# A change to a kernel

A Trainium2 kernel in Tile for eight cores. Each change is traced through the code before it is run; then its result is given, and at the end why.

## The inputs

From the reference program:

~~~python
D_MODEL = 1024
BATCH = 1
SEQ = 1024
DEPTH = 1
HEAD_DIM = 64
DILATIONS = (1, 4, 16)
KEYS_PER_QUERY = 128
WINDOWS = tuple(KEYS_PER_QUERY * d for d in DILATIONS)
N_GROUPS = len(DILATIONS)
HEADS_PER_GROUP = 4
ATT_HEADS = N_GROUPS * HEADS_PER_GROUP
ATT_WIDTH = ATT_HEADS * HEAD_DIM
ATT_OUT_WIDTH = HEADS_PER_GROUP * HEAD_DIM
QUERY_BLOCK = 64
N_BUCKETS = 32
MAX_DISTANCE = WINDOWS[-1]
RWKV_HEADS = D_MODEL // HEAD_DIM
RWKV_WIDTH = RWKV_HEADS * HEAD_DIM
DECAY_LORA = 64
ICLR_LORA = 64
GATE_LORA = 128
RWKV_COLS = 3 * RWKV_WIDTH + DECAY_LORA + ICLR_LORA + GATE_LORA
N_BRANCHES = 2
IN_COLS = 3 * ATT_WIDTH + RWKV_COLS + N_BRANCHES * D_MODEL
D_FF = 4 * D_MODEL
NORM_EPS = 1e-6
LN_X_EPS = 64e-5
L2_EPS = 1e-12
kernel_name = "hybrid_dilated_attn_rwkv7_gated_block"
_drawn_inputs = setup_float32
def setup_float32(seed: int = 0) -> dict:
    key = jax.random.key(0)
    ks = jax.random.split(key, 32)
    L = DEPTH
    nrm = lambda k, shape, scale: jax.random.normal(k, shape, jnp.float32) * scale
    gain = lambda k, shape: 1.0 + 0.05 * jax.random.normal(k, shape, jnp.float32)
    return {
        "x": nrm(ks[0], (BATCH, SEQ, D_MODEL), 1.0),
        "rel_bias": nrm(ks[1], (N_BUCKETS, ATT_HEADS), 0.2),
        "norm_mix_pre": gain(ks[2], (L, D_MODEL)),
        "norm_mix_post": gain(ks[3], (L, D_MODEL)),
        "norm_ffn_pre": gain(ks[4], (L, D_MODEL)),
        "norm_ffn_post": gain(ks[5], (L, D_MODEL)),
        "w_in": nrm(ks[6], (L, D_MODEL, IN_COLS), D_MODEL ** -0.5),
        "b_gate": nrm(ks[7], (L, N_BRANCHES * D_MODEL), 0.02),
        "shift_mu": jax.random.uniform(ks[8], (L, RWKV_COLS), jnp.float32),
        "w0": jax.random.uniform(ks[9], (L, RWKV_WIDTH), jnp.float32, -6.0, 1.0),
        "w_w2": nrm(ks[10], (L, DECAY_LORA, RWKV_WIDTH), 0.1 * DECAY_LORA ** -0.5),
        "a0": nrm(ks[11], (L, RWKV_WIDTH), 0.1),
        "w_a2": nrm(ks[12], (L, ICLR_LORA, RWKV_WIDTH), 0.5 * ICLR_LORA ** -0.5),
        "w_g2": nrm(ks[13], (L, GATE_LORA, RWKV_WIDTH), GATE_LORA ** -0.5),
        "k_k": 0.85 + 0.05 * jax.random.normal(ks[14], (L, RWKV_WIDTH), jnp.float32),
        "k_a": gain(ks[15], (L, RWKV_WIDTH)),
        "r_k": nrm(ks[16], (L, RWKV_HEADS, HEAD_DIM), 0.1),
        "ln_x_w": gain(ks[17], (L, RWKV_WIDTH)),
        "ln_x_b": nrm(ks[18], (L, RWKV_WIDTH), 0.02),
        "w_att_branch": nrm(ks[19], (L, ATT_OUT_WIDTH, D_MODEL), ATT_OUT_WIDTH ** -0.5),
        "w_rwkv_branch": nrm(ks[20], (L, RWKV_WIDTH, D_MODEL), RWKV_WIDTH ** -0.5),
        "w_out": nrm(ks[21], (L, D_MODEL, D_MODEL), D_MODEL ** -0.5),
        "w_ffn1": nrm(ks[22], (L, D_MODEL, D_FF), D_MODEL ** -0.5),
        "w_ffn2": nrm(ks[23], (L, D_FF, D_MODEL), D_FF ** -0.5),
    }
def setup_float32(seed=0):
    import zlib
    import numpy as np
    out = dict(_drawn_inputs(seed))
    spreads = {}
    factors = {'b_gate': 8.0, 'w_w2': 8.0, 'ln_x_b': 4.038}
    for name, (base, spread) in spreads.items():
        noise = np.random.default_rng([zlib.crc32(name.encode()), seed]).standard_normal(out[name].shape)
        drawn = base * np.exp(spread * noise) if base else spread * noise
        out[name] = __import__('jax').numpy.asarray(drawn.astype(out[name].dtype))
    for name, factor in factors.items():
        out[name] = (out[name] * factor).astype(out[name].dtype)
    return out
def setup_inputs():
    return {k: jnp.asarray(v).astype(jnp.bfloat16) for k, v in setup_float32(0).items()}
~~~

## The kernel

This version passes the check below. Parts that the changes do not touch are left out, as marked.

~~~python
import math
import ml_dtypes
import numpy as np
import concourse.bass as bass
from concourse import mybir
BF = mybir.dt.bfloat16
F32 = mybir.dt.float32
ACTF = mybir.ActivationFunctionType
ALU = mybir.AluOpType
AX = mybir.AxisListType
GROUPS = [list(range(8))]
C8 = ("core_a", "core_b", "hbm")
# ... lines 13 to 31 left out
def _consts():
    i = np.arange(128)
    r, c = i[:, None] % 64, np.arange(64)[None, :]
    ident = np.eye(128, dtype=np.float32)
# ... lines 36 to 39 left out
    same = (i[:, None] // 64) == (i[None, :] // 64)
# ... lines 41 to 74 left out
def kernel(tc, ins, outs):
    nc = tc.nc
    pe, act, dve, pool, sp = nc.tensor, nc.scalar, nc.vector, nc.gpsimd, nc.sync
    PS = bass.MemoryType.PSUM
    pid = nc.partition_id()
    hh = pid // 2
    par = pid % 2
    c_const = nc.inline_tensor(_consts(), name="kconst")
# ... lines 83 to 85 left out
    with ExitStack() as ctx:
        cp = ctx.enter_context(tc.tile_pool(name="const", bufs=1))
        wp = ctx.enter_context(tc.tile_pool(name="wbig", bufs=5, side="right"))
        psa = ctx.enter_context(tc.tile_pool(name="psa", bufs=2, space=PS))
        psb = ctx.enter_context(tc.tile_pool(name="psb", bufs=4, space=PS))
        def A():
            return psa.tile([128, 1024], F32, name="pa", tag="pa")
        def B(dt=F32):
            return psb.tile([128, 512] if dt is F32 else [128, 1024], dt, name="pb", tag="pb")
        p2 = ctx.enter_context(ExitStack())
        pp = p2.enter_context(tc.tile_pool(name="rw", bufs=1))
        p1 = ctx.enter_context(ExitStack())
        xp = p1.enter_context(tc.tile_pool(name="proj", bufs=1, side="right"))
        p0 = ExitStack()
        x0 = p0.enter_context(tc.tile_pool(name="xload", bufs=1))
# ... lines 101 to 108 left out
        warm = cp.tile([128, 128], BF, name="warm")
        pool.memset(warm[:], 0.0)
        mhalf = cp.tile([128, 16], F32, name="mhalf")
        pool.memset(mhalf[:], -0.5)
        pw = cp.tile([128, 1], F32, name="pw")
        pool.memset(pw[:], 1.0)
        pool.tensor_tensor(pw[:], pw[:], mhalf[:, 0:1], ALU.pow)
        wps = psb.tile([128, 512], F32, name="pb", tag="pb")
        for _ in range(48):
            pe.matmul(wps[:, 0:128], warm[:], warm[:], start=True, stop=True)
        lnb10 = cp.tile([128, 1], F32, name="lnb10")
        pool.memset(lnb10[:], 10.0 * math.log(2.0))
        rstm = pp.tile([128, 512], BF, name="rstm")
        pool.memset(rstm[:], 1.0)
        pool.memset(rstm[:].rearrange("p (c t) -> p c t", t=64)[:, :, 0:1], 0.0)
        EL = pp.tile([128, 16, 66], BF, name="EL")
        pool.memset(EL[:, :, 0:1], 1.0)
# ... lines 126 to 139 stand in the diff
        sp.dma_start(out=prow[7:8, :], in_=ins["k_k"][:, :])
        sp.dma_start(out=prow[8:9, :], in_=ins["k_a"][:, :])
# ... lines 142 to 148 stand in the diff
            sp.dma_start(out=relb[0:32, g:g + 1], in_=ins["rel_bias"][:, bass.ds(hh + 4 * g, 1)])
        oh = [x0.tile([33, 1024], BF, name="oh0", tag="oh", bufs=1), x0.tile([33, 1024], BF, name="oh1", tag="oh1", bufs=1)]
# ... lines 151 to 164 stand in the diff
        m_lower, m_l1t, m_first_t, m_upneg, m_upinc = (K(i) for i in range(5))
        m_lvl = {2: K(5), 4: K(6), 8: K(7), 16: K(8), 32: K(9)}
        id64 = K(10)
        hind = cst[:, NCC - 8:NCC - 6]
        svec_bf = cst[:, NCC - 6:NCC - 4]
        wlo2 = cp.tile([128, 128], BF, name="wlo2")
        sp.dma_start(out=wlo2[0:64, :], in_=ins["w_w2"][0, :, :])
        sp.dma_start(out=wlo2[64:128, :], in_=ins["w_a2"][0, :, :])
        wg2 = cp.tile([128, 128], BF, name="wg2")
        sp.dma_start(out=wg2[:], in_=ins["w_g2"][0, :, :])
        wg = xp.tile([128, 8, 256], BF, name="wg")
        sp.dma_start(out=wg[:], in_=w_in[0, :, bass.ds(pid * 256 + GC, 256)].rearrange("(k p) c -> p k c", p=128))
        AORD = [(0, 0), (0, 1), (0, 2), (1, 1), (1, 2), (1, 0), (2, 1), (2, 2), (2, 0)]
        wa = xp.tile([128, 8, 576], BF, name="wa")
        for j, (s, g) in enumerate(AORD):
            sp.dma_start(out=wa[:, :, j * 64:(j + 1) * 64],
                         in_=w_in[0, :, bass.ds(hh * 64 + (s * 12 + g * 4) * 64, 64)].rearrange("(k p) c -> p k c", p=128))
        lnwb = cp.tile([128, 2, 128], BF, name="lnwb")
        sp.dma_start(out=lnwb[:, 0], in_=ins["ln_x_w"][0:1, :].broadcast_to([128, 128]))
        sp.dma_start(out=lnwb[:, 1], in_=ins["ln_x_b"][0:1, :].broadcast_to([128, 128]))
        lnw, lnb = lnwb[:, 0], lnwb[:, 1]
        def wtile(pl, src, kk):
            t = pl.tile([128, kk, 4096 // kk], BF, name="wb", tag="wb")
            sp.dma_start(out=t[:], in_=src.rearrange("(k p) c -> p k c", p=128))
            return t
        wsrc = [(ins["w_rwkv_branch"][0, j * 512:(j + 1) * 512, :], 4) for j in range(2)]
        wsrc += [(ins["w_out"][0, j * 512:(j + 1) * 512, :], 4) for j in range(2)]
        wsrc += [(ins["w_ffn1"][0, :, j * 512:(j + 1) * 512], 8) for j in range(8)]
        wsrc += [(ins["w_ffn2"][0, j * 512:(j + 1) * 512, :], 4) for j in range(8)]
        wts = []
# ... lines 195 to 201 stand in the diff
            pool.tensor_scalar(dst, src, 1.0 / 1024, eps, ALU.mult, ALU.add)
            pool.tensor_tensor(dst, dst, mhalf[:, 0:n], ALU.pow)
        hT = xp.tile([128, 8, 1024], BF, name="hT")
        diag = x0.tile([128, 8, 128], BF, name="diag")
        for n in range(8):
            jk = A()
            if n % 2 == 0:
                act.activation(jk[:], xt[n][:], ACTF.Square, accum_out=ssq[:, n:n + 1])
            else:
# ... lines 211 to 216 stand in the diff
        dve.tensor_copy(par_t[:], pt[:, 0:28])
        omu = cp.tile([128, 5], F32, name="omu")
        dve.tensor_scalar(omu[:], par_t[:, 0:5], -1.0, 1.0, ALU.mult, ALU.add)
        hb = cp.tile([128, 2], F32, name="hb")
        dve.tensor_scalar(hb[:], par_t[:, 5:7], 0.5, None, ALU.mult)
        hbg = cp.tile([128, 2], F32, name="hbg")
        dve.tensor_scalar(hbg[:], par_t[:, 26:28], 0.5, None, ALU.mult)
        kac = cp.tile([128, 2], F32, name="kac")
        dve.tensor_scalar(kac[:, 1:2], par_t[:, 8:9], 0.5, None, ALU.mult)
        dve.tensor_scalar(kac[:, 0:1], par_t[:, 8:9], -0.5, 1.0, ALU.mult, ALU.add)
        for i, parts in enumerate((((0, 0, 512), (0, 512, 512)), ((0, 0, 256), (1, 256, 256), (1, 512, 128), (2, 640, 384)))):
            ps = A()
            for g, o, w in parts:
                pe.matmul(ps[0:1, o:o + w], relb[:, g:g + 1], oh[i][:, o:o + w], start=True, stop=True)
# ... lines 231 to 247 stand in the diff
        def bt0_load(r, a):
            t = pp.tile([128, 640], BF, name="bt0", tag="bt0", bufs=4)
            n0 = 512 + 128 * a
            sp.dma_start(out=t[:, 0:n0], in_=bass.AP(bias_dram, 131 - 128 * a - 2 * r, [[4, 128], [1, n0]]))
            return t
        for a in range(2):
            n1 = 128 + 128 * a
            t = pp.tile([128, 2, n1], BF, name=f"bt12_{a}")
            for g in (1, 2):
                off = LVEC[0] + (g - 1) * LVEC[1] + 128 - 128 * a
# ... lines 258 to 263 stand in the diff
        dve.tensor_copy(svec[:], svec_bf)
        lsend = pp.tile([128, 2, 128], BF, name="lsend")
        ps = B()
        for j in range(2):
            for k in range(8):
                pe.matmul(ps[:, j * 128:(j + 1) * 128], wl[:, k, j * 128:(j + 1) * 128], hT[:, k, bass.ds(pid * 128, 128)], start=(k == 0), stop=(k == 7))
        dve.tensor_copy(lsend[:].rearrange("p a b -> p (a b)"), ps[:, 0:256])
        lrec = [pp.tile([128, 8, 128], BF, name=f"lrec{j}") for j in range(2)]
        AG = dict(repeat="R p f -> S p R f")
        coll((lrec[0][:], lsend[:, 0], AG), (lrec[1][:], lsend[:, 1], AG))
        HT = [slice(0, 512), slice(512, 1024)]
        def shift(src, mi, out, hf):
            t = HT[hf]
            o = out if out.shape[1] == 512 else out[:, t]
            f1 = pp.tile([128, 512], BF, name="f1", tag="f1", bufs=4)
            act.activation(f1[:], src[:, t], ACTF.Copy, scale=omu[:, mi:mi + 1])
            if hf == 0:
                dve.scalar_tensor_tensor(o[:, 1:512], src[:, 0:511], par_t[:, mi:mi + 1], f1[:, 1:512], ALU.mult, ALU.add)
                pool.tensor_copy(o[:, 0:1], f1[:, 0:1])
            else:
                dve.scalar_tensor_tensor(o, src[:, 511:1023], par_t[:, mi:mi + 1], f1[:], ALU.mult, ALU.add)
        def proj(j):
            ps = A()
            for nf in range(2):
                for k in range(8):
                    pe.matmul(ps[:, HT[nf]], wr[:, j, k, :], hT[:, k, HT[nf]], start=(k == 0), stop=(k == 7))
            return ps
        def T2(name):
            return pp.tile([128, 1024], BF, name=name)
# ... lines 293 to 354 stand in the diff
                return ap.rearrange("p (b c t) -> p b c t", c=2, t=64)
            def el(off):
                return EL[:].rearrange("p (b c) t -> p b c t", c=2)[:, bs, :, off:off + 64]
            for c in range(2):
# ... lines 359 to 369 stand in the diff
        def K4(name, shape, dt=BF):
            return p3.tile(shape, dt, name=name, tag="k4", bufs=4)
        H = [slice(0, 64), slice(64, 128)]
        def m2(mask2, n):
            return mask2.rearrange("p (a c) -> p a c", a=1).broadcast_to([128, n, mask2.shape[1]])
        def uv(t, h):
            return t[:].rearrange("p (b h) c -> p b h c", h=2)[:, :, h, :]
        def v3(ap, n):
            return ap.rearrange("p (b c) -> p b c", b=n)
        btl_b = lambda b: btl[:, b * 128:(b + 1) * 128]
        ktl_b = lambda b: ktl[:, b * 128:(b + 1) * 128]
        QB = [range(0, 4), range(4, 8)]
        QS = [slice(0, 4), slice(4, 8)]
        QU = [slice(0, 8), slice(8, 16)]
        Nm, T_, TT_, RB = U("Nm"), U("T_"), U("TT_"), U("RB")
        Bt = K4("Bt", [128, 16, 128])
        KR = K4("KR", [128, 16, 2, 64])
        vt, be, ke = U("vt"), U("be"), U("ke")
        flq = lambda tl, q: tl[:, QU[q], :].rearrange("p b c -> p (b c)")
        for q in range(2):
            psn = [B(), B()]
            for b in QB[q]:
                for h in range(2):
                    for c in range(2):
                        pe.matmul(psn[h][H[c], (b % 4) * 64:(b % 4 + 1) * 64], AR[H[h], b, 0, H[c]], btl_b(b)[H[h], H[c]], start=True, stop=True, skip_group_check=True)
# ... lines 395 to 433 left out
        for lv in (2, 4, 8, 16, 32):
# ... lines 435 to 437 left out
            for q in range(2):
                ps = B()
                for j in range(8):
                    u = q * 8 + j
                    for c in range(2):
                        pe.matmul(ps[H[c], j * 64:(j + 1) * 64], Nm[H[c], u, :], TT_[H[c], u, :], start=True, stop=True, skip_group_check=True)
                dve.tensor_tensor(G[:, QU[q]], v3(ps[:], 8), m2(m_lvl[lv], 8), ALU.mult)
            for q in range(2):
                ps = B()
                if q == 1:
                    pe.matmul(ps[:], ident, flq(TT_, q), start=True, stop=False, skip_group_check=True)
                for j in range(8):
                    u = q * 8 + j
                    for c in range(2):
                        pe.matmul(ps[H[c], j * 64:(j + 1) * 64], T_[H[c], u, :], G[H[c], u, :], start=(q == 0), stop=True, skip_group_check=True)
                if q == 1:
                    act.activation(flq(TTn, q), ps[:], ACTF.Copy)
                else:
                    dve.tensor_tensor(flq(TTn, q), ps[:], flq(TT_, q), ALU.add)
                if Tn is not None:
                    ps = B()
                    pe.matmul(ps[:], ident, flq(T_, q), start=True, stop=False, skip_group_check=True)
                    for j in range(8):
                        u = q * 8 + j
                        for c in range(2):
                            pe.matmul(ps[H[c], j * 64:(j + 1) * 64], G[H[c], u, :], T_[H[c], u, :], start=False, stop=True, skip_group_check=True)
                    act.activation(flq(Tn, q), ps[:], ACTF.Copy)
# ... lines 465 to 470 stand in the diff
        S = U("S")
        pool.memset(S[:, 0, :], 0.0)
        Rp = p3.tile([128, 8, 128], BF, name="Rp", tag="u", bufs=12)
        yi = K4("yi", [128, 8, 2, 64], F32)
        for q in range(2):
            for r in range(2):
                ps = B()
                for j in range(4):
                    u = q * 8 + r * 4 + j
                    for c in range(2):
                        pe.matmul(ps[H[c], j * 128:(j + 1) * 128], TT_[H[c], u, :], Bt[H[c], u, :], start=True, stop=True, skip_group_check=True)
                o = PQ[:, q * 8 + r * 4:q * 8 + r * 4 + 4, :].rearrange("p b c -> p (b c)")
                if r == 0:
                    act.activation(o, ps[:], ACTF.Copy)
                else:
                    dve.tensor_copy(o, ps[:])
            psm = [B(), B()]
            for b in QB[q]:
                col = slice((b % 4) * 64, (b % 4) * 64 + 64)
                for h in range(2):
                    for c in range(2):
                        pe.matmul(psm[c][H[h], col], PQ[H[c], 2 * b + h, 0:64], be[H[c], 2 * b + h, :], start=True, stop=True, skip_group_check=True)
            for c in range(2):
                act.activation(Ms[:].rearrange("p (b c) j -> p b c j", c=2)[:, QS[q], c, :], v3(psm[c][:, 0:256], 4), ACTF.Copy)
# ... lines 495 to 505 left out
        dve.tensor_copy(S[:, 1, :], De[:, 0, :])
        for c in range(1, 15):
            ps = B()
            for h in range(2):
                pe.matmul(ps[H[h], 0:64], Ms[H[h], c, :], S[H[h], c, :], start=True, stop=True, skip_group_check=True)
            dve.scalar_tensor_tensor(De[:, c, :], S[:, c, :], eLC[:, c:c + 1], De[:, c, :], ALU.mult, ALU.add)
            dve.scalar_tensor_tensor(S[:, c + 1, :], ps[:, 0:64], eLC[:, c:c + 1], De[:, c, :], ALU.mult, ALU.add)
        for q in range(2):
            psr = [B(), B()]
            for b in QB[q]:
                col = slice((b % 4) * 64, (b % 4) * 64 + 64)
                for h in range(2):
                    for c in range(2):
                        pe.matmul(psr[c][H[h], col], PQ[H[c], 2 * b + h, 0:64], RB[H[c], 2 * b + h, :], start=True, stop=True, skip_group_check=True)
            for c in range(2):
                dve.tensor_tensor(Rp[:, QS[q], H[c]], v3(psr[c][:, 0:256], 4), AR[:, QS[q], 1, H[c]], ALU.add)
            psy = [B(), B()]
            for b in QB[q]:
                col = slice((b % 4) * 64, (b % 4) * 64 + 64)
                for h in range(2):
                    u = 2 * b + h
                    for c in range(2):
                        pe.matmul(psy[h][H[c], col], RB[H[c], u, :], PQ[H[c], u, 64:128], start=True, stop=False, skip_group_check=True)
                    for c in range(2):
# ... lines 530 to 592 stand in the diff
            ps = A()
            for k in range(8):
                pe.matmul(ps[0:m, 0:512].rearrange("p (r i) -> p r i", r=2), wa[:, k, c0:c0 + m], hown(k)[:, :, :, 0], start=(k == 0), stop=(k == 7))
            t = pp.tile([m, 512], BF, name=name)
            if scale is None:
                dve.tensor_copy(t[:], ps[0:m, 0:512])
            else:
                act.activation(t[:], ps[0:m, 0:512], ACTF.Copy, scale=scale)
            return t
        t1 = attn_proj(0, 128, svec[:, 1:2], "t1")
        t2 = attn_proj(128, 128, svec[:, 0:1], "t2")
        t3 = attn_proj(256, 64, None, "t3")
        ps = A()
        for nf in range(2):
            for k in range(8):
                pe.matmul(ps[0:64, nf * 512:(nf + 1) * 512], wa[:, k, 320:384], hT[:, k, nf * 512:(nf + 1) * 512], start=(k == 0), stop=(k == 7))
        k0 = pp.tile([64, 1024], BF, name="k0")
        dve.tensor_copy(k0[:], ps[0:64, :])
        ps = A()
        for r in range(2):
            for a in range(2):
                for k in range(8):
                    j = r * 2 + a
                    pe.matmul(ps[:, j * 128:(j + 1) * 128], hown(k)[:, r, a * 128:(a + 1) * 128, 0], wa[:, k, 384:512], start=(k == 0), stop=(k == 7))
        v12 = pp.tile([128, 4, 128], BF, name="v12")
        dve.tensor_copy(v12[:].rearrange("p a b -> p (a b)"), ps[:, 0:512])
        for n in range(8):
            for k in range(8):
# ... lines 621 to 626 stand in the diff
        sp.dma_start(out=watt[:], in_=ins["w_att_branch"][0, :, :].rearrange("(h p) c -> p h c", p=64))
        wload(wpb, 4)
        oT = pp.tile([64, 8, 2, 32], BF, name="oT")
        for r in range(2):
# ... lines 631 to 675 stand in the diff
                    elif j < wA // 128:
                        vb = v12[:, r * 2 + j - n0 // 128, 64:128]
                    else:
                        vb = v12[:, r * 2 + j - wA // 128, 0:64]
                    pe.matmul(po[0:64, 0:128], vb, PT[:, j, :], start=(j == 0), stop=(j == nb - 1))
                dve.tensor_copy(oT[:, 4 * a:4 * a + 4, r, :], po[0:64, 0:128].rearrange("p (s i) -> p s i", s=4))
        oall = cp.tile([64, 8, 64], BF, name="oall")
        thg = cp.tile([128, 16, 128], BF, name="thg")
        coll((thg[:].rearrange("p (r j) f -> p r (j f)", j=2), gsend[:].rearrange("p s j f -> p s (j f)"), A2A),
             (oall[:], oT[:].rearrange("p s r i -> p s (r i)"), A2A))
        att_n = cp.tile([64, 4, 128], BF, name="att_n")
# ... lines 687 to 690 left out
        pa = A()
        for m in range(8):
            for h in range(4):
                pe.matmul(pa[:, m * 128:(m + 1) * 128], watt[:, h, m * 128:(m + 1) * 128], att_n[:, h, :], start=(h == 0), stop=(h == 3))
        fl2 = lambda ap: ap.rearrange("p a b -> p (a b)")
        dve.scalar_tensor_tensor(fl2(m0), fl2(thg[:, 0:8]), 1.0, pa[:], ALU.add, ALU.mult)
        coll((rall[:], orw[:].rearrange("p (b h) i -> p b (h i)", h=2), A2A))
        p2.close()
        wp2 = ctx.enter_context(tc.tile_pool(name="wbig2", bufs=9, side="right"))
# ... lines 700 to 708 left out
        for hf in range(2):
# ... lines 710 to 727 left out
        po = A()
# ... lines 729 to 786 left out
        for nf in range(2):
# ... lines 788 to 792 left out
~~~

## The check

Each version is built for the chip and then run in the instruction-level simulator with its race detector on. The run must end, and the outputs must be finite and agree with the reference within bounds. A version can fail by a data race, a semaphore race, a deadlock, NaN or inf, wrong values, a read of memory that it has not written, or a refusal by the build. The simulator fills memory that was never written with NaN and refuses most reads of bytes that still belong to an earlier tile. Tile gives a tile its slot at its first write; tiles of one tag take their slots in the order in which the code first writes them, while other ready work may be reordered; a deadlock over slots is found when the kernel is built.

## Change 1, to the kernel above

~~~diff
--- before.py
+++ after.py
@@ -126,14 +126,17 @@
         NCC = 4 * 128 + 11 * 64 + 8
         cst = cp.tile([128, NCC], BF, name="cst")
         sp.dma_start(out=cst[:, 0:128], in_=c_const[:, 0:128])
+        prow1 = cp.tile([8, 128], BF, name="prow1")
+        pool.dma_start(out=prow1[:], in_=ins["norm_mix_pre"][0, :].rearrange("(a b) -> a b", a=8))
         xt = [x0.tile([128, 1024], BF, name=f"x{n}") for n in range(8)]
         for n in range(8):
             (sp if n % 2 == 0 else act).dma_start(out=xt[n][:], in_=ins["x"][0, n * 128:(n + 1) * 128, :])
+        w_in = ins["w_in"]
+        R0 = 2304
+        GC = R0 + 3328
         prow = cp.tile([28, 128], BF, name="prow")
-        sp.dma_start(out=prow[10:18, :], in_=ins["norm_mix_pre"][0, :].rearrange("(a b) -> a b", a=8))
         mu = ins["shift_mu"]
-        for j in range(3):
-            sp.dma_start(out=prow[j:j + 1, :], in_=mu[0:1, bass.ds(pid * 128 + j * 1024, 128)])
+        sp.dma_start(out=prow[0:3, :], in_=mu[0, 0:3072].rearrange("(a b) -> a b", a=3)[:, bass.ds(pid * 128, 128)])
         sp.dma_start(out=prow[3:5, :], in_=mu[0, 3072:3328].rearrange("(a b) -> a b", a=2))
         sp.dma_start(out=prow[5:6, :], in_=ins["w0"][:, :])
         sp.dma_start(out=prow[6:7, :], in_=ins["a0"][:, :])
@@ -142,7 +145,13 @@
         sp.dma_start(out=prow[9:10, :], in_=ins["r_k"][0, :, :].flatten().rearrange("(a b) -> a b", a=1))
         sp.dma_start(out=prow[18:26, :], in_=ins["norm_ffn_pre"][0, :].rearrange("(a b) -> a b", a=8))
         sp.dma_start(out=prow[26:28, :], in_=ins["b_gate"][0, :].rearrange("(a b) -> a b", a=2))
-        w_in = ins["w_in"]
+        sp.dma_start(out=prow[10:18, :], in_=ins["norm_mix_pre"][0, :].rearrange("(a b) -> a b", a=8))
+        wl = xp.tile([128, 8, 256], BF, name="wl")
+        sp.dma_start(out=wl[:], in_=w_in[0, :, R0 + 3072:R0 + 3328].rearrange("(k p) c -> p k c", p=128))
+        sp.dma_start(out=cst[:, 128:], in_=c_const[:, 128:])
+        wr = xp.tile([128, 3, 8, 128], BF, name="wr")
+        for j in (1, 0, 2):
+            sp.dma_start(out=wr[:, j], in_=w_in[0, :, bass.ds(pid * 128 + R0 + j * 1024, 128)].rearrange("(k p) c -> p k c", p=128))
         relb = cp.tile([33, 3], BF, name="relb")
         pool.memset(relb[32:33, :], 1.0)
         for g in range(3):
@@ -151,14 +160,6 @@
         sp.dma_start(out=oh[0][:, :], in_=c_onehot[:, bass.ds(1 - par, 1024)])
         sp.dma_start(out=oh[1][:, 0:256], in_=c_onehot[:, bass.ds(1025 - par, 256)])
         sp.dma_start(out=oh[1][:, 256:1024], in_=c_onehot[:, 1281:2049])
-        R0 = 2304
-        GC = R0 + 3328
-        wl = xp.tile([128, 8, 256], BF, name="wl")
-        sp.dma_start(out=wl[:], in_=w_in[0, :, R0 + 3072:R0 + 3328].rearrange("(k p) c -> p k c", p=128))
-        sp.dma_start(out=cst[:, 128:], in_=c_const[:, 128:])
-        wr = xp.tile([128, 3, 8, 128], BF, name="wr")
-        for j in (1, 0, 2):
-            sp.dma_start(out=wr[:, j], in_=w_in[0, :, bass.ds(pid * 128 + R0 + j * 1024, 128)].rearrange("(k p) c -> p k c", p=128))
         ident, flip, ones_blk, half_i = (cst[:, i * 128:(i + 1) * 128] for i in range(4))
         def K(i):
             return cst[:, 512 + i * 64:512 + (i + 1) * 64]
@@ -195,7 +196,6 @@
         def wload(pl, n):
             for _ in range(n):
                 wts.append(wtile(pl, *wsrc[len(wts)]))
-        wload(wp, 5)
         ssq = cp.tile([128, 9], F32, name="ssq")
         rst = cp.tile([128, 9], F32, name="rst")
         def rsq(dst, src, n, eps):
@@ -211,6 +211,21 @@
                 dve.scalar_tensor_tensor(jk[:], xt[n][:], 1.0, xt[n][:], ALU.mult, ALU.mult, accum_out=ssq[:, n:n + 1])
             rsq(rst[:, n:n + 1], ssq[:, n:n + 1], 1, 1e-6)
             dve.tensor_scalar(diag[:, n], ident, rst[:, n:n + 1], None, ALU.mult)
+        pt1 = B(BF)
+        pe.transpose(pt1[:, 0:8], prow1[:], ident[0:8, 0:8])
+        gmix = cp.tile([128, 8], F32, name="gmix")
+        dve.tensor_copy(gmix[:], pt1[:, 0:8])
+        def evac_scaled(i, out, in_, scale_ap):
+            if i % 2 == 0:
+                act.activation(out, in_, ACTF.Copy, scale=scale_ap)
+            else:
+                dve.tensor_scalar(out, in_, scale_ap, None, ALU.mult)
+        for hf in range(2):
+            for k in range(8):
+                ps = B()
+                for n in range(4):
+                    pe.matmul(ps[:, n * 128:(n + 1) * 128], xt[hf * 4 + n][:, k * 128:(k + 1) * 128], diag[:, hf * 4 + n], start=True, stop=True)
+                evac_scaled(k, hT[:, k, hf * 512:(hf + 1) * 512], ps[:], gmix[:, k:k + 1])
         pt = B(BF)
         pe.transpose(pt[:, 0:28], prow[:, :], ident[0:28, 0:28])
         par_t = cp.tile([128, 28], F32, name="par_t")
@@ -231,17 +246,6 @@
             bvec = x0.tile([1, 1024], BF, name="bvec", tag="bvec", bufs=2)
             dve.tensor_copy(bvec[:], ps[0:1, :])
             sp.dma_start(out=bias_dram[:, i * 1024:(i + 1) * 1024], in_=bvec[:])
-        def evac_scaled(i, out, in_, scale_ap):
-            if i % 2 == 0:
-                act.activation(out, in_, ACTF.Copy, scale=scale_ap)
-            else:
-                dve.tensor_scalar(out, in_, scale_ap, None, ALU.mult)
-        for hf in range(2):
-            for k in range(8):
-                ps = B()
-                for n in range(4):
-                    pe.matmul(ps[:, n * 128:(n + 1) * 128], xt[hf * 4 + n][:, k * 128:(k + 1) * 128], diag[:, hf * 4 + n], start=True, stop=True)
-                evac_scaled(k, hT[:, k, hf * 512:(hf + 1) * 512], ps[:], par_t[:, 10 + k:11 + k])
         p0.close()
         p3 = p2.enter_context(tc.tile_pool(name="units", bufs=1))
         bt12 = {}
@@ -258,6 +262,7 @@
                 sp.dma_start(out=t[:, g - 1, :], in_=bass.AP(bias_dram, off, [[1, 128], [1, n1]]))
             bt12[a] = t
         bt0s = {(r, a): bt0_load(r, a) for r in range(2) for a in range(2)}
+        wload(wp, 5)
         hrk = cp.tile([128, 2], BF, name="hrk")
         dve.tensor_scalar(hrk[:], hind, par_t[:, 9:10], None, ALU.mult)
         svec = cp.tile([128, 2], F32, name="svec")
@@ -293,62 +298,61 @@
         def tmp(name, dt=BF):
             return pp.tile([128, 512], dt, name=name, tag="tmp" if dt is BF else "tmpf", bufs=12 if dt is BF else 3)
         kx, vx = T2("kx"), T2("vx")
+        lr = [lrec[j][:].rearrange("p r f -> p (r f)") for j in range(2)]
+        hs = range(2)
         kps = proj(1)
+        for hf in hs:
+            shift(kps[:], 1, kx[:], hf)
+        ksq, kkr, kkn, ssc, rs, rx = ([tmp(n, F32 if n == "ssc" else BF) for _ in hs] for n in ("ksq", "kkr", "kkn", "ssc", "rs", "rx"))
+        for hf in hs:
+            act.activation(ksq[hf][:], kx[:, HT[hf]], ACTF.Square, scale=par_t[:, 7:8])
+        for hf in hs:
+            dve.tensor_scalar(kkr[hf][:], kx[:, HT[hf]], par_t[:, 7:8], None, ALU.mult)
         rps = proj(0)
-        kkr, kkn = [None] * 2, [None] * 2
-        lr = [lrec[j][:].rearrange("p r f -> p (r f)") for j in range(2)]
-        for hf in range(2):
-            t = HT[hf]
-            shift(kps[:], 1, kx[:], hf)
-            kkr[hf] = tmp("kkr")
-            dve.tensor_scalar(kkr[hf][:], kx[:, t], par_t[:, 7:8], None, ALU.mult)
-            ksq = tmp("ksq")
-            act.activation(ksq[:], kx[:, t], ACTF.Square, scale=par_t[:, 7:8])
+        for hf in hs:
             ss = B()
-            pe.matmul(ss[:], ones_blk, ksq[:], start=True, stop=True)
-            ssc = tmp("ssc", F32)
-            dve.tensor_scalar(ssc[:], ss[:], 1e-24, None, ALU.max)
-            act.activation(ssc[:], ssc[:], ACTF.Ln, scale=float(2.0 ** 20))
-            rs = tmp("rs")
-            act.activation(rs[:], ssc[:], ACTF.Exp, scale=-0.5, bias=lnb10[:, 0:1])
-            kkn[hf] = tmp("kkn")
-            dve.tensor_tensor(kkn[hf][:], kkr[hf][:], rs[:], ALU.mult)
+            pe.matmul(ss[:], ones_blk, ksq[hf][:], start=True, stop=True)
+            dve.tensor_scalar(ssc[hf][:], ss[:], 1e-24, None, ALU.max)
+        for hf in hs:
+            act.activation(ssc[hf][:], ssc[hf][:], ACTF.Ln, scale=float(2.0 ** 20))
+        for hf in hs:
+            act.activation(rs[hf][:], ssc[hf][:], ACTF.Exp, scale=-0.5, bias=lnb10[:, 0:1])
+        for hf in hs:
+            dve.tensor_tensor(kkn[hf][:], kkr[hf][:], rs[hf][:], ALU.mult)
+        for hf in hs:
+            shift(rps[:], 0, rx[hf][:], hf)
+        fwa, th = ([tmp(n) for _ in hs] for n in ("fwa", "th"))
+        for hf in hs:
+            shift(lr[0], 3, fwa[hf][:], hf)
+            act.activation(th[hf][0:64, :], fwa[hf][0:64, :], ACTF.Tanh)
         AR = pp.tile([128, 8, 2, 128], BF, name="AR")
         EmL, ta, btl, ktl, rk, sg = T2("EmL"), T2("ta"), T2("btl"), T2("ktl"), T2("rk"), T2("sg")
         eLC = pp.tile([128, 16], F32, name="eLC")
         cdec = -0.5 * math.exp(-0.5)
         v8 = lambda ap: ap.rearrange("p (c t) -> p c t", t=64)
-        for hf in range(2):
+        tw, L = ([tmp(n, F32) for _ in hs] for n in ("tw", "L"))
+        for hf in hs:
+            zw = B()
+            pe.matmul(zw[:], wlo2[0:64, :], th[hf][0:64, :], start=True, stop=True)
+            act.activation(tw[hf][:], zw[:], ACTF.Tanh, bias=hb[:, 0:1], scale=0.5)
+            dve.tensor_scalar(tw[hf][:], tw[hf][:], cdec, cdec, ALU.mult, ALU.add)
+            dve.tensor_tensor_scan(L[hf][:], rstm[:], tw[hf][:], 0.0, ALU.mult, ALU.add)
+        for hf in hs:
+            za = B()
+            pe.matmul(za[:], wlo2[64:128, :], fwa[hf][64:128, :], start=True, stop=True)
+            act.activation(ta[:, HT[hf]], za[:], ACTF.Tanh, bias=hb[:, 1:2], scale=0.5)
+        vps = proj(2)
+        for hf in hs:
             t = HT[hf]
             cs8 = slice(hf * 8, hf * 8 + 8)
             bs = slice(hf * 4, hf * 4 + 4)
-            fwa = tmp("fwa")
-            shift(lr[0], 3, fwa[:], hf)
-            th = tmp("th")
-            act.activation(th[0:64, :], fwa[0:64, :], ACTF.Tanh)
-            zw, za = B(), B()
-            pe.matmul(zw[:], wlo2[0:64, :], th[0:64, :], start=True, stop=True)
-            pe.matmul(za[:], wlo2[64:128, :], fwa[64:128, :], start=True, stop=True)
-            tw = tmp("tw", F32)
-            act.activation(tw[:], zw[:], ACTF.Tanh, bias=hb[:, 0:1], scale=0.5)
-            act.activation(ta[:, t], za[:], ACTF.Tanh, bias=hb[:, 1:2], scale=0.5)
-            dve.tensor_scalar(tw[:], tw[:], cdec, cdec, ALU.mult, ALU.add)
-            L = tmp("L", F32)
-            dve.tensor_tensor_scan(L[:], rstm[:], tw[:], 0.0, ALU.mult, ALU.add)
-            L3 = v8(L[:])
+            L3 = v8(L[hf][:])
             act.activation(EL[:, cs8, 1:65], L3, ACTF.Exp)
-            act.activation(EmL[:, t], L[:], ACTF.Exp, scale=-1.0)
+            act.activation(EmL[:, t], L[hf][:], ACTF.Exp, scale=-1.0)
             act.activation(eLC[:, cs8], L3[:, :, 63], ACTF.Exp)
-            rx = tmp("rx")
-            shift(rps[:], 0, rx[:], hf)
-            a05 = tmp("a05")
+            a05, bet, km, k2 = (tmp(n) for n in ("a05", "bet", "km", "k2"))
             dve.tensor_scalar(a05[:], ta[:, t], 0.5, 0.5, ALU.mult, ALU.add)
-            bet = tmp("bet")
             dve.tensor_tensor(bet[:], kkn[hf][:], a05[:], ALU.mult)
-            km = tmp("km")
-            dve.tensor_scalar(km[:], ta[:, t], kac[:, 1:2], kac[:, 0:1], ALU.mult, ALU.add)
-            k2 = tmp("k2")
-            dve.tensor_tensor(k2[:], kx[:, t], km[:], ALU.mult)
             def ar(i):
                 return AR[:, bs, i, :].rearrange("p b (c t) -> p b c t", t=64)
             def b3(ap):
@@ -359,11 +363,12 @@
                 dve.tensor_tensor(ar(0)[:, :, c], b3(kkn[hf][:])[:, :, c], el(0)[:, :, c], ALU.mult)
             dve.tensor_tensor(btl[:, t], bet[:], EmL[:, t], ALU.mult)
             for c in range(2):
-                dve.tensor_tensor(ar(1)[:, :, c], b3(rx[:])[:, :, c], el(1)[:, :, c], ALU.mult)
+                dve.tensor_tensor(ar(1)[:, :, c], b3(rx[hf][:])[:, :, c], el(1)[:, :, c], ALU.mult)
+            dve.tensor_scalar(km[:], ta[:, t], kac[:, 1:2], kac[:, 0:1], ALU.mult, ALU.add)
+            dve.tensor_tensor(k2[:], kx[:, t], km[:], ALU.mult)
             dve.tensor_tensor(ktl[:, t], k2[:], EmL[:, t], ALU.mult)
-            pool.tensor_tensor(rk[:, t], rx[:], k2[:], ALU.mult)
-        vps = proj(2)
-        for hf in range(2):
+            pool.tensor_tensor(rk[:, t], rx[hf][:], k2[:], ALU.mult)
+        for hf in hs:
             shift(vps[:], 2, vx[:], hf)
         def U(name):
             return p3.tile([128, 16, 64], BF, name=name, tag="u", bufs=12)
@@ -465,6 +470,28 @@
             T_, TT_ = Tn, TTn
             if lv in (2, 4):
                 side_work(0 if lv == 2 else 1)
+            if lv == 8:
+                for hf in range(2):
+                    shift(lr[1], 4, sg[:], hf)
+                act.activation(sg[:], sg[:], ACTF.Tanh, scale=0.5)
+                pool.tensor_scalar(sg[:], sg[:], 0.5, 0.5, ALU.mult, ALU.add)
+                bps = B()
+                for b in range(8):
+                    pe.matmul(bps[:, b * 2:b * 2 + 2], rk[:, b * 128:(b + 1) * 128], hrk[:], start=True, stop=True)
+                bon = p3.tile([128, 16], F32, name="bon")
+                dve.tensor_copy(bon[:], bps[:, 0:16])
+                gt, lg, pre = U("gt"), U("lg"), U("pre")
+                pool.tensor_tensor(pre[:], vt[:], bon[:].rearrange("p (u o) -> p u o", o=1).broadcast_to([128, 16, 64]), ALU.mult)
+                r8 = lambda t: t[:].rearrange("p (b h) i -> p b (h i)", h=2)
+                pool.tensor_tensor(r8(pre), r8(pre), m2(lnb, 8), ALU.add)
+                for hf in range(2):
+                    gps = B()
+                    for j in range(4):
+                        b = hf * 4 + j
+                        pe.matmul(gps[:, j * 128:(j + 1) * 128], sg[:, b * 128:(b + 1) * 128], wg2[:], start=True, stop=True)
+                    act.activation(r8(gt)[:, QS[hf], :], v3(gps[:], 4), ACTF.Copy)
+                pool.tensor_tensor(pre[:], pre[:], gt[:], ALU.mult)
+                pool.tensor_tensor(r8(lg), r8(gt), m2(lnw, 8), ALU.mult)
         PQ = K4("PQ", [128, 16, 128])
         Ms = U("Ms")
         De = K4("De", [128, 16, 64], F32)
@@ -530,63 +557,40 @@
                         pe.matmul(psy[h][H[c], col], KR[H[c], u, 1, :], vt[H[c], u, :], start=False, stop=True, skip_group_check=True)
             for h in range(2):
                 act.activation(yi[:, QS[q], h, :], v3(psy[h][:, 0:256], 4), ACTF.Copy)
-        for hf in range(2):
-            shift(lr[1], 4, sg[:], hf)
-        act.activation(sg[:], sg[:], ACTF.Tanh, scale=0.5)
-        pool.tensor_scalar(sg[:], sg[:], 0.5, 0.5, ALU.mult, ALU.add)
-        bps = B()
-        for b in range(8):
-            pe.matmul(bps[:, b * 2:b * 2 + 2], rk[:, b * 128:(b + 1) * 128], hrk[:], start=True, stop=True)
-        bon = p3.tile([128, 16], F32, name="bon")
-        dve.tensor_copy(bon[:], bps[:, 0:16])
-        gt, lg, pre = U("gt"), U("lg"), U("pre")
-        pool.tensor_tensor(pre[:], vt[:], bon[:].rearrange("p (u o) -> p u o", o=1).broadcast_to([128, 16, 64]), ALU.mult)
-        r8 = lambda t: t[:].rearrange("p (b h) i -> p b (h i)", h=2)
-        pool.tensor_tensor(r8(pre), r8(pre), m2(lnb, 8), ALU.add)
-        for hf in range(2):
-            gps = B()
-            for j in range(4):
-                b = hf * 4 + j
-                pe.matmul(gps[:, j * 128:(j + 1) * 128], sg[:, b * 128:(b + 1) * 128], wg2[:], start=True, stop=True)
-            act.activation(r8(gt)[:, QS[hf], :], v3(gps[:], 4), ACTF.Copy)
-        pool.tensor_tensor(pre[:], pre[:], gt[:], ALU.mult)
-        pool.tensor_tensor(r8(lg), r8(gt), m2(lnw, 8), ALU.mult)
         st = p3.tile([128, 16, 6], F32, name="st")
         mv = p3.tile([128, 16, 2], F32, name="mv")
         rr = p3.tile([128, 16], F32, name="rr")
         yn, orw = U("yn"), U("orw")
-        for q in range(2):
-            us = QU[q]
+        nmr = p3.tile([128, 16], F32, name="nmr")
+        for b0, b1 in ((0, 4), (4, 6), (6, 8)):
+            us = slice(2 * b0, 2 * b1)
+            nb_ = b1 - b0
             psy = [B(), B()]
-            for b in QB[q]:
-                for h in range(2):
-                    for c in range(2):
-                        pe.matmul(psy[h][H[c], (b % 4) * 64:(b % 4 + 1) * 64], Rp[H[h], b, H[c]], S[H[h], 2 * b + c, :], start=True, stop=True, skip_group_check=True)
+            for b in range(b0, b1):
+                for h in range(2):
+                    for c in range(2):
+                        pe.matmul(psy[h][H[c], (b - b0) * 64:(b - b0 + 1) * 64], Rp[H[h], b, H[c]], S[H[h], 2 * b + c, :], start=True, stop=True, skip_group_check=True)
             for h in range(2):
-                dve.tensor_tensor(yi[:, QS[q], h, :], yi[:, QS[q], h, :], v3(psy[h][:, 0:256], 4), ALU.add)
-            for b in QB[q]:
+                dve.tensor_tensor(yi[:, b0:b1, h, :], yi[:, b0:b1, h, :], v3(psy[h][:, 0:nb_ * 64], nb_), ALU.add)
+            for b in range(b0, b1):
                 for h in range(2):
                     u = b * 2 + h
                     dve.bn_stats(st[:, u, :], yi[:, b, h, :])
                     dve.bn_aggr(mv[:, u, :], st[:, u, :])
             pool.tensor_scalar(rr[:, us], mv[:, us, 1], 1.0, 64e-5, ALU.mult, ALU.add)
-            pool.tensor_tensor(rr[:, us], rr[:, us], mhalf[:, 0:8], ALU.pow)
-            for b in QB[q]:
+            pool.tensor_tensor(rr[:, us], rr[:, us], mhalf[:, 0:2 * nb_], ALU.pow)
+            dve.scalar_tensor_tensor(nmr[:, us], mv[:, us, 0], -1.0, rr[:, us], ALU.mult, ALU.mult)
+            for b in range(b0, b1):
                 for h in range(2):
                     u = b * 2 + h
-                    dve.tensor_scalar(yn[:, u, :], yi[:, b, h, :], mv[:, u, 0:1], rr[:, u:u + 1], ALU.subtract, ALU.mult)
+                    if h == 0:
+                        dve.tensor_scalar(yn[:, u, :], yi[:, b, h, :], mv[:, u, 0:1], rr[:, u:u + 1], ALU.subtract, ALU.mult)
+                    else:
+                        act.activation(yn[:, u, :], yi[:, b, h, :], ACTF.Identity, scale=rr[:, u:u + 1], bias=nmr[:, u:u + 1])
             dve.tensor_tensor(yn[:, us, :], yn[:, us, :], lg[:, us, :], ALU.mult)
             dve.tensor_tensor(orw[:, us, :], yn[:, us, :], pre[:, us, :], ALU.add)
         A2A = dict(rearrange="R p S f -> S p R f")
         rall = cp.tile([128, 8, 128], BF, name="rall")
-        gsend = pp.tile([128, 8, 2, 128], BF, name="gsend")
-        for j in range(2):
-            ps = A()
-            for nf in range(2):
-                for k in range(8):
-                    pe.matmul(ps[:, nf * 512:(nf + 1) * 512], wg[:, k, j * 128:(j + 1) * 128], hT[:, k, nf * 512:(nf + 1) * 512], start=(k == 0), stop=(k == 7))
-            for nf in range(2):
-                act.activation(gsend[:, nf * 4:nf * 4 + 4, j, :], ps[:, nf * 512:(nf + 1) * 512].rearrange("p (s f) -> p s f", s=4), ACTF.Tanh, scale=0.5, bias=hbg[:, j:j + 1])
         def hown(k):
             return hT[:, k, :].rearrange("p (i r q) -> p r i q", r=2, q=2)[:, :, :, bass.ds(par, 1)]
         def attn_proj(c0, m, scale, name):
@@ -621,6 +625,14 @@
                 pe.matmul(ps[:, 512 + n * 64:512 + (n + 1) * 64], hT[:, k, n * 128:(n + 1) * 128], wa[:, k, 512:576], start=(k == 0), stop=(k == 7))
         v0 = pp.tile([128, 8, 64], BF, name="v0")
         dve.tensor_copy(v0[:].rearrange("p a b -> p (a b)"), ps[:, 512:1024])
+        gsend = pp.tile([128, 8, 2, 128], BF, name="gsend")
+        for j in range(2):
+            ps = A()
+            for nf in range(2):
+                for k in range(8):
+                    pe.matmul(ps[:, nf * 512:(nf + 1) * 512], wg[:, k, j * 128:(j + 1) * 128], hT[:, k, nf * 512:(nf + 1) * 512], start=(k == 0), stop=(k == 7))
+            for nf in range(2):
+                act.activation(gsend[:, nf * 4:nf * 4 + 4, j, :], ps[:, nf * 512:(nf + 1) * 512].rearrange("p (s f) -> p s f", s=4), ACTF.Tanh, scale=0.5, bias=hbg[:, j:j + 1])
         p1.close()
         wpb = ctx.enter_context(tc.tile_pool(name="wbigb", bufs=4, side="right"))
         watt = wpb.tile([64, 4, 1024], BF, name="watt", bufs=1)
@@ -631,45 +643,49 @@
             for a in range(2):
                 n0, n1 = 512 + 128 * a, 128 + 128 * a
                 wA = n0 + n1
-                sA, sB = A(), A()
+                nk = wA + n1
+                nb = nk // 128
+                sA = A()
+                sB = A() if a == 1 else None
+                gb = (sB, 0) if a == 1 else (sA, wA)
                 bt0 = bt0s[r, a]
                 q = slice(r * 256 + a * 128, r * 256 + (a + 1) * 128)
                 kb = 384 * a
+                sb = gb[0][:, gb[1]:gb[1] + n1]
                 pe.matmul(sA[:, 0:512], flip, bt0[:, 0:512], start=True, stop=False, skip_group_check=True)
                 if a == 1:
                     pe.matmul(sA[:, 512:640], flip, bt0[:, 512:640], start=True, stop=False, skip_group_check=True)
                 pe.matmul(sA[:, n0:wA], flip, bt12[a][:, 1, :], start=(a == 0), stop=False, skip_group_check=True)
-                pe.matmul(sB[:, 0:n1], flip, bt12[a][:, 0, :], start=True, stop=False, skip_group_check=True)
+                pe.matmul(sb, flip, bt12[a][:, 0, :], start=(a == 1), stop=False, skip_group_check=True)
                 pe.matmul(sA[:, 0:512], t1[0:64, q], k0[:, kb:kb + 512], start=False, stop=True, skip_group_check=True)
                 if a == 1:
                     pe.matmul(sA[:, 512:640], t1[0:64, q], k0[:, kb + 512:kb + 640], start=False, stop=True, skip_group_check=True)
                 pe.matmul(sA[:, n0:wA], t2[0:64, q], t3[:, r * 256:r * 256 + n1], start=False, stop=True, skip_group_check=True)
-                pe.matmul(sB[:, 0:n1], t1[64:128, q], t2[64:128, r * 256:r * 256 + n1], start=False, stop=True, skip_group_check=True)
+                pe.matmul(sb, t1[64:128, q], t2[64:128, r * 256:r * 256 + n1], start=False, stop=True, skip_group_check=True)
                 mx = pp.tile([128, 4], F32, name="mx", tag="mx", bufs=2)
-                dve.reduce_max(mx[:, 0:1], sA[:, 0:wA], AX.X)
-                dve.reduce_max(mx[:, 1:2], sB[:, 0:n1], AX.X)
-                dve.reduce_max(mx[:, 2:3], mx[:, 0:2], AX.X, negate=True)
                 P = pp.tile([128, 1152], BF, name="P", tag="P", bufs=1)
                 sm = pp.tile([128, 4], F32, name="sm", tag="sm", bufs=2)
-                act.activation(P[:, 0:wA], sA[:, 0:wA], ACTF.Exp, bias=mx[:, 2:3], accum_out=sm[:, 0:1])
-                act.activation(P[:, wA:wA + n1], sB[:, 0:n1], ACTF.Exp, bias=mx[:, 2:3], accum_out=sm[:, 1:2])
-                dve.tensor_tensor(sm[:, 2:3], sm[:, 0:1], sm[:, 1:2], ALU.add)
+                if a == 0:
+                    dve.reduce_max(mx[:, 2:3], sA[:, 0:nk], AX.X, negate=True)
+                    act.activation(P[:, 0:nk], sA[:, 0:nk], ACTF.Exp, bias=mx[:, 2:3], accum_out=sm[:, 2:3])
+                else:
+                    dve.reduce_max(mx[:, 0:1], sA[:, 0:wA], AX.X)
+                    dve.reduce_max(mx[:, 1:2], sb, AX.X)
+                    dve.reduce_max(mx[:, 2:3], mx[:, 0:2], AX.X, negate=True)
+                    act.activation(P[:, 0:wA], sA[:, 0:wA], ACTF.Exp, bias=mx[:, 2:3], accum_out=sm[:, 0:1])
+                    act.activation(P[:, wA:nk], sb, ACTF.Exp, bias=mx[:, 2:3], accum_out=sm[:, 1:2])
+                    dve.tensor_tensor(sm[:, 2:3], sm[:, 0:1], sm[:, 1:2], ALU.add)
                 dve.reciprocal(sm[:, 3:4], sm[:, 2:3])
-                dg = pp.tile([128, 128], BF, name="dg", tag="dg", bufs=2)
-                dve.tensor_scalar(dg[:], ident, sm[:, 3:4], None, ALU.mult)
-                nb = (wA + n1) // 128
-                pA = A()
-                pB = A()
+                dve.tensor_scalar(P[:, 0:nk], P[:, 0:nk], sm[:, 3:4], None, ALU.mult)
                 PT = pp.tile([128, 9, 128], BF, name="PT", tag="PT", bufs=1)
+                pt_ = psa.tile([128, 2048], BF, name="pt", tag="pa")
                 for j in range(nb):
-                    dst = pA[:, j * 128:(j + 1) * 128] if j < 8 else pB[:, 512:640]
-                    pe.matmul(dst, P[:, j * 128:(j + 1) * 128], dg[:], start=True, stop=True)
+                    pe.transpose(pt_[:, j * 128:(j + 1) * 128], P[:, j * 128:(j + 1) * 128], ident)
                 m = min(nb, 8)
-                act.activation(PT[:, 0:m // 2, :].rearrange("p a b -> p (a b)"), pA[:, 0:m // 2 * 128], ACTF.Copy)
-                dve.tensor_copy(PT[:, m // 2:m, :].rearrange("p a b -> p (a b)"), pA[:, m // 2 * 128:m * 128])
+                act.activation(PT[:, 0:m, :].rearrange("p a b -> p (a b)"), pt_[:, 0:m * 128], ACTF.Copy)
                 if nb > 8:
-                    act.activation(PT[:, 8, :], pB[:, 512:640], ACTF.Copy)
-                po = pB
+                    dve.tensor_copy(PT[:, 8, :], pt_[:, 1024:1152])
+                po = sA
                 for j in range(nb):
                     if j < n0 // 128:
                         vb = v0[:, 3 * a + j, :]
~~~

### Trace

1. Hunks in order.
- Loads: new `prow1` (cp, [8,128], Pool queue). The three `mu` row loads become one. `w_in`, `R0`, `GC`, `wl`, `wr` and the second `cst` load move up.
- `wload(wp, 5)` moves after `bt0s`.
- New `pt1`/`gmix`; the hT loop moves before `par_t` and scales by `gmix`.
- RWKV preparation is regrouped by half: tag `tmp` (12 slots), `tmpf` (3), psa `kps`, `rps`, `vps`.
- The `gt`/`lg`/`pre` block moves into the level loop at `lv == 8` (tag `u`, 12 slots).
- The output norm runs over block ranges (0,4), (4,6), (6,8), with new `nmr` and an ACT Identity.
- `gsend` moves after `v0`.
- Attention: at a=0 the third score block goes into `sA` instead of `sB`; P is normalised in place; bf16 transposes go into `pt_`; `po = sA`.

2. Loads. `mu[0, 0:3072]` seen as three rows, sliced at `pid * 128`, gives offsets a*1024 + pid*128, the same three rows as the old loop. `w_in`, `R0` and `GC` are bound before `wl`, `wr` and `wg`. `prow[10:18]` is still written, so the 28-row transpose reads no unwritten row.

3. `gmix`. `prow1` is written by its DMA and `ident` by the first `cst` DMA. The transpose `pt1[:, 0:8]` is bf16 to bf16 with an even count. The value equals the old `par_t[:, 10:18]`. hT reads `xt` and `diag` before `p0.close()`. Closed by `dve.tensor_copy(gmix[:], pt1[:, 0:8])`.

4. Could `tmpf` with 3 slots deadlock? First writes run ssc0, ssc1, tw0, L0, tw1, L1. ssc0 and ssc1 end at the `rs` Exp; tw0 ends at its scan. When L1 is written, L0, tw1 and L1 are live: three. It fits.

5. Tag `tmp`: ksq, kkr, rs, kkn and rx take ten slots, and fwa0 and th0 make twelve. fwa1 and th1 need two slots back; ksq0 and ksq1 are finished after the `ss` matmuls, earlier in the code. In the last loop kkn and rx (four) plus a05, bet, km and k2 per half stay at or below twelve, because fwa, th, kkr and rs have ended. Slots come from a free pool, so kkn1 need not be displaced by bet1.

6. psa: kps ends with the kx shifts and rps with the rx shifts, both before `vps = proj(2)`. `rx[hf][:]` has width 512, so `shift` writes it whole. `k2` is written before `ktl` and `rk` read it.

7. Tag `u` at lv 8. After the level, Nm, RB, vt, be, ke, T_ and TT_ are seven live tiles; pre, gt and lg make ten. At lv 16, G, TTn and Tn would make thirteen, but gt ends at `pool.tensor_tensor(r8(lg), r8(gt), m2(lnw, 8), ALU.mult)`, which depends on nothing in lv 16. Twelve fit. lv 32 has no Tn and reaches eleven. Lines 395 to 433 and 435 to 437 are left out; the printed names fit.

8. Inputs of the moved block: `rk`, `hrk`, `lr[1]`, `wg2`, `lnw` and `lnb` all have earlier writers; `vt` is named before the loop, though its writer is in lines left out. `sg` is written by both shifts, then Tanh.

9. Output norm. Ranges give `us` of 0:8, 8:12 and 12:16; `mhalf[:, 0:2 * nb_]` is 8, 4, 4 wide. ACT computes yi*rr + nmr with nmr = -mean*rr, equal to the DVE form. Row halves `Rp[H[h]]` write separate tiles `psy[h]`. Sound. `gsend` still precedes `p1.close()`, so `wg` and `hT` are live.

10. Attention sizes. a=0: n0=512, n1=128, wA=640, nk=768, nb=6. a=1: n0=640, n1=256, wA=896, nk=1152, nb=9. At a=0, `sb` is `sA[:, 640:768]`, in the second bank (512 to 1023), beside `sA[:, 512:640]`.

11. Do the written bits work there? The flip into 512:640 has `start=True` and clears the bank. The flip into 640:768 has start False and finds clear bits, so it overwrites. The two score matmuls then add. Arithmetic is right, given queue order on the PE.

12. Which PE rows do the two score matmuls use? `pe.matmul(sA[:, n0:wA], t2[0:64, q], ...)` contracts partitions 0 to 63, row tile 0. The next PE instruction in the code, `pe.matmul(sb, t1[64:128, q], t2[64:128, ...])`, contracts 64 to 127, row tile 64. Both are 64-row tiles and both write all 128 partitions of the second bank of `sA`, 128 fp32 columns each. Before, the second went to `sB`, another bank.

13. Does anything order them? They write disjoint columns and neither reads the other's result. Both run on the PE, so only queue order holds. On the TensorE page, the Trainium skill says matmuls in different row groups run concurrently, with starts about 4 ns apart. Its PSUM page says different row tiles may not write one bank at the same time, that software must synchronise them, and that such writes raise a collision at four or more columns. Program order therefore does not close this.

14. Is a wait supplied elsewhere? No reader stands between the two; the first reader is `reduce_max` over `sA[:, 0:nk]`, after both. Bank tracking in Tile serialises two different engines, and gives two TensorE instructions queue order only. The remaining printed matmuls agree with a rule being kept: `psn[h]` for rows `H[h]`, `psm[c]` for rows `H[c]`, and `ps[H[c]]` with rows `H[c]`, where quadrants differ. At a=1, `sA` takes rows 0 to 63 and `sB` rows 64 to 127. Only a=0 breaks it, at r=0 and r=1.

15. Rest of attention. `pt_` is 4 KiB, two banks; j=8 lands at column 1024, the second bank. The bf16 transpose pairs are aligned. Slots at a=1: sA, sB, pt_ on two; sB ends with its Exp, before P is complete, so pt_ can take its slot. `po = sA` starts bank 0 afresh after the Exp reads. `P` times `sm[:, 3:4]` scales per query row, like the old `dg`.

16. Forecast. Slots, bits, shapes and values close. The finding is two back-to-back PE writes from row tiles 0 and 64 into one PSUM bank and the same quadrants at a=0, with nothing ordering them: a bank conflict, met on the first attention trip. The remaining doubt is whether the detector sees TensorE against TensorE.

Verdict before the run: it fails with a data race (chance of passing: 30 in 100).

### Result

The version failed with a data race.

~~~text
concourse.bass_interp.WorkerRaceCondition: Worker process crashed during simulation: 1 (exit code 1), 2 (exit code 1), 3 (exit code 1), 4 (exit code 1), 5 (exit code 1), 6 (exit code 1), 7 (exit code 1), 8 (exit code 1)
Worker 1 raised bass_rust.PsumBankConflict: PSUM bank conflict (core 0): PE WRITE(pa_2124) and the earlier PE WRITE(pa_2124) both use PSUM bank 3, partitions 0-31, and nothing orders them: the earlier instruction is PE instruction #2292 and engine PE is only synchronized with PE instructions through #2274. PSUM collision: two Tensor Engine matmuls from different row tiles (stationary operands at SBUF partitions 0 and 64, tiling mode 64x128) write the same PSUM bank quadrant (partitions 0-127 and 0-127) without ordering. The PE array runs different row tiles of one tiling mode concurrently; on  [cut]
Prior Instruction I-2129 :  PE Matmult out=[dt.float32@pa_2124_set+512:[[1024, 128], [1, 128]]] in=[dt.bfloat16@t3_1948_set:[[512, 64], [1, 128]], dt.bfloat16@t2_1937_set:[[512, 64], [1, 128]]] start_tensor_calc=False stop_tensor_calc=True tile_size=(64, 128) tile_position=(0, 0) ldweights=False  layer=timed_kernel
Current Instruction I-2130 :  PE Matmult out=[dt.float32@pa_2124_set+640:[[1024, 128], [1, 128]]] in=[dt.bfloat16@t2_1937_set+32768:[[512, 64], [1, 128]], dt.bfloat16@t1_1926_set+32768:[[512, 64], [1, 128]]] start_tensor_calc=False stop_tensor_calc=True tile_size=(64, 128) tile_position=(64, 0) ldweights=False  update:S[PE_88]+=5 layer=timed_kernel
Prior Instruction Traceback:
File "kernel.py", line 663, in kernel
pe.matmul(sA[:, n0:wA], t2[0:64, q], t3[:, r * 256:r * 256 + n1], start=False, stop=True, skip_group_check=True)
~~~

## Trying a fix

Steps 12 to 14 found it. I-2129 is `t2[0:64, q]` into `sA[:, n0:wA]`, tile_position (0, 0), offset 512; I-2130 is `t1[64:128, q]` into `sb`, tile_position (64, 0), offset 640. Both use bank 3. A zero-padded 128-row product keeps the joined block without two row tiles.

~~~diff
--- before.py
+++ after.py
@@ -607,4 +607,7 @@
         t2 = attn_proj(128, 128, svec[:, 0:1], "t2")
         t3 = attn_proj(256, 64, None, "t3")
+        k1z = pp.tile([128, 2, 128], BF, name="k1z")
+        pool.memset(k1z[0:64, :, :], 0.0)
+        dve.tensor_copy(k1z[64:128, :, :], t2[64:128, :].rearrange("p (r i) -> p r i", r=2)[:, :, 0:128])
         ps = A()
         for nf in range(2):
@@ -658,9 +661,12 @@
                 pe.matmul(sA[:, n0:wA], flip, bt12[a][:, 1, :], start=(a == 0), stop=False, skip_group_check=True)
                 pe.matmul(sb, flip, bt12[a][:, 0, :], start=(a == 1), stop=False, skip_group_check=True)
+                if a == 0:
+                    pe.matmul(sb, t1[:, q], k1z[:, r, :], start=False, stop=True, skip_group_check=True)
                 pe.matmul(sA[:, 0:512], t1[0:64, q], k0[:, kb:kb + 512], start=False, stop=True, skip_group_check=True)
                 if a == 1:
                     pe.matmul(sA[:, 512:640], t1[0:64, q], k0[:, kb + 512:kb + 640], start=False, stop=True, skip_group_check=True)
                 pe.matmul(sA[:, n0:wA], t2[0:64, q], t3[:, r * 256:r * 256 + n1], start=False, stop=True, skip_group_check=True)
-                pe.matmul(sb, t1[64:128, q], t2[64:128, r * 256:r * 256 + n1], start=False, stop=True, skip_group_check=True)
+                if a == 1:
+                    pe.matmul(sb, t1[64:128, q], t2[64:128, r * 256:r * 256 + n1], start=False, stop=True, skip_group_check=True)
                 mx = pp.tile([128, 4], F32, name="mx", tag="mx", bufs=2)
                 P = pp.tile([128, 1152], BF, name="P", tag="P", bufs=1)
~~~

At a=0 the second bank gets two flips, the 128-row product and then one matmul of row tile 0, the same full-then-tiled order as the flips already have. The zero rows add nothing to the product. `k1z` takes 512 bytes per partition in `pp`, as much as the removed `dg` with two buffers. Remaining risks are the space total and a later fault that the stop hid, for example in the bf16 transposes; both look small. Chance of passing: 85 in 100.

The patched version passed the check.

The run confirms that the conflict is gone and that nothing behind it fails the check; the patched version was not run on a chip. The patch cures the fault: at `a == 0` no matmul of row tile 64 writes `sA`. It keeps the joined block and gives up the 64-row product there, for one tile, a memset and a copy. A separate `sB` at `a == 0` would also mend it, but would undo the joined block.

## Why change 1 failed

The deciding rule stands on the Trainium skill's PSUM page: different row tiles of one tiling mode may not write one bank quadrant at the same time, and software has to order them. The message shows that PE queue order does not count as that ordering: the two matmuls follow each other on the PE, and it reports that nothing orders them. Before the change, the second product went to `sB`, another PSUM tile and so other banks.

The hazard is real on trn2: the skill records error 1004 at four or more fp32 columns per matmul, and these write 128. This kernel was not run on a chip.

The trace in hindsight. The forecast was right. Step 12 named the pair and step 13 decided it, by refusing queue order across row tiles; step 14 looked for a wait and found none. Step 7 rests on left-out lines: the tag of `G` and the missing `Tn` at lv 32 are not printed. Step 8 leaves the writer of `vt` unseen. The first result settles the doubt in step 16: the detector does report PE against PE. It also settles that the build succeeded, so no slot deadlock was found in the tags of steps 4, 5 and 7. The patched version passed the whole check, so the values of the parts that the first run did not reach agree with the reference as well.

To carry over. When a change moves a matmul's output into a bank that another matmul also writes, compare the start partitions of their stationary operands: two row tiles of one tiling mode need separate banks, separate quadrants, or a wait or an explicit drain between them, because PE program order does not order them.
